# A change to a kernel

A Trainium2 kernel in raw Bass. Each change is traced through the code before it is run; then its result is given, and at the end why.

## The inputs

From the reference program:

~~~python
D_MODEL = 1024
BATCH = 1
SEQ = 512
DEPTH = 1
N_HEADS_A = 8
HEAD_DIM_A = 64
ROT_DIM = HEAD_DIM_A // 4
ROPE_THETA = 500000.0
N_HEADS_IDX = 8
HEAD_DIM_IDX = 64
TOPK_MAX = 256
Q_BLOCK = 128
N_HEADS_R = 4
HEAD_DIM_RK = 128
HEAD_DIM_RV = 256
RET_CHUNK = 128
RET_THETA = 10000.0
D_FF = 2816
NORM_EPS = 1e-6
NEG = -1e30
SPLIT_SIZES = (
    N_HEADS_A * HEAD_DIM_A,
    N_HEADS_A * HEAD_DIM_A,
    N_HEADS_A * HEAD_DIM_A,
    N_HEADS_IDX * HEAD_DIM_IDX,
    HEAD_DIM_IDX,
    N_HEADS_IDX,
    N_HEADS_R * HEAD_DIM_RK,
    N_HEADS_R * HEAD_DIM_RK,
    N_HEADS_R * HEAD_DIM_RV,
    N_HEADS_R * HEAD_DIM_RV,
    D_MODEL,
    D_MODEL,
)
D_IN = sum(SPLIT_SIZES)
D_MIX = D_MODEL
NSA_HEADS = 8
NSA_KV_GROUPS = 2
NSA_HEAD_DIM = 64
NSA_HPG = NSA_HEADS // NSA_KV_GROUPS
CMP_BLOCK = 32
CMP_STRIDE = 16
CMP_HIDDEN = 256
SLC_BLOCK = 64
SLC_TOPK = 8
WINDOW = 512
FORCE_SCORE = 1e4
GLA_HEADS = 4
GLA_DK = 64
GLA_DV = 128
GLA_GATE_RANK = 16
GLA_TAU = 16.0
def setup_inputs(seed=0):
    out = dict(first_inputs(seed))
    for name, value in second_inputs(seed + 1).items():
        if name != "x":
            out[name + "_2"] = value
    return out
def setup_inputs(seed=0):
    import zlib
    import numpy as np
    out = dict(_drawn_inputs(seed))
    spreads = {}
    factors = {'b_ada': 4.107,
     'norm1_w': 7.286,
     'gn_w': 8.0,
     'norm2_w': 7.428,
     'nsa_q_norm_2': 8.0,
     'nsa_k_norm_2': 8.0,
     'cmp_pos_k_2': 8.0,
     'cmp_pos_v_2': 2.724,
     'gla_b_gate_2': 2.895,
     'conv_b_2': 4.06,
     'gla_out_norm_2': 2.957}
    for name, (base, spread) in spreads.items():
        noise = np.random.default_rng([zlib.crc32(name.encode()), seed]).standard_normal(out[name].shape)
        drawn = base * np.exp(spread * noise) if base else spread * noise
        out[name] = __import__('jax').numpy.asarray(drawn.astype(out[name].dtype))
    for name, factor in factors.items():
        out[name] = (out[name] * factor).astype(out[name].dtype)
    return out
~~~

## The kernel

This version passes the check below. Parts that the changes do not touch are left out, as marked.

~~~python
import numpy as np
import concourse.bass as bass
from concourse import mybir
from contextlib import ExitStack
S, D, P, T = 512, 1024, 128, 4
FF = 2816
NEG = -1e30
GONE = -3e38
def const_columns():
    f = np.float32
    p = np.arange(P)
    tri = np.where(p[None, :] <= p[:, None], 0.0, NEG)
# ... lines 13 to 19 left out
    after = (same & (p[:, None] > p[None, :])).astype(f)
    half = (p[:, None] // 64 == np.arange(2)[None, :]).astype(f)
# ... lines 22 to 32 left out
    ks = 128 ** -0.5
# ... lines 34 to 51 left out
    def block(key, w, rows, cols, kt=2, first=0, among=None, start=0):
# ... lines 53 to 97 left out
    def mark(self, *events):
        self.n += 1
        for ev in events:
            assert self.known or ev not in self.at, ev
            assert not self.known or self.at[ev] == self.n, ev
            self.at[ev] = self.n
        return self.sem, 1
    def of(self, event):
        return self.sem, (self.at[event] if self.known else 1)
# ... lines 107 to 113 left out
    def wait_ge(self, sem, value):
        if value > self.seen.get(sem.name, 0):
            self.seen[sem.name] = value
            self.eng.wait_ge(sem, value)
# ... lines 118 to 123 left out
class Weave:
    def __init__(self, ticks, begin):
        self.ticks, self.begin, self.k, self.due, self.sides = ticks, begin, 0, [], []
    def steps(self, name):
        while self.k < len(self.ticks) and self.ticks[self.k][0] == name:
            self.begin(self.k)
            yield self.ticks[self.k][1]
            self.k += 1
            self.run(self.k)
            for entry in list(self.sides):
                if self.k % entry[1] == 0 and next(entry[0], "end") == "end":
                    self.sides.remove(entry)
# ... lines 136 to 139 left out
    def after(self, n, f):
        self.due.append((self.k + n, f))
# ... lines 142 to 145 left out
    def finish(self):
        self.settle()
        for entry in list(self.sides):
            for _ in entry[0]:
                self.settle()
            self.sides.remove(entry)
        self.settle()
def schedule(chunks):
    place = {(c[0], c[1]): i for i, c in enumerate(chunks)}
    ticks = []
    def tok(key, nj):
# ... lines 157 to 163 stand in the diff
        ticks.extend((name, (t, n, j), place[keys[n], j], t == T - 1) for t, (n, j) in order)
# ... lines 165 to 168 left out
        ticks.extend((key, (None, k), place[key, k], True) for k in range(16))
        ticks.extend((key, (t, k), place[key, k], t == T - 1) for t in range(T) for k in range(16, 22))
# ... lines 171 to 177 stand in the diff
    tok("ap1", 2)
    tok("rp0", 4)
    for key in ("rp1", "wo0", "wo1"):
        tile(key, [key], 4, 2)
    up("up")
    down("dn")
# ... lines 184 to 191 stand in the diff
    down("2dn")
    sums = {i for i, c in enumerate(chunks) if c[0].startswith("ada")}
# ... lines 194 to 196 left out
    avail, at, slot, before = [(v, None) for v in range(NH)], NP, {}, {}
    hi_at, done, load_at = ([[] for _ in ticks] for _ in range(3))
    lows, used, load = [], set(range(NP)), NP + NR
    for k, (name, what, i, last) in enumerate(ticks):
# ... lines 201 to 234 left out
def program(nc, x_in, cst_in, prm_in, bc_in, brow_in, wst, out):
    f32, f32r = mybir.dt.float32, mybir.dt.float32r
    ALU, ACT, AX = mybir.AluOpType, mybir.ActivationFunctionType, mybir.AxisListType
    MUL, ADD, SUB, MAX, MIN = ALU.mult, ALU.add, ALU.subtract, ALU.max, ALU.min
# ... lines 239 to 241 left out
    place, ticks, hi_at, done_at, load_at, slot, before = schedule(chunks)
# ... lines 243 to 246 left out
    with ctx:
# ... lines 248 to 251 left out
        X = sb("X", [P, T, D])
# ... lines 253 to 260 left out
        BC = sb("BC", [P, D])
# ... lines 262 to 266 left out
        ST = sb("ST", [P, 640])
# ... lines 268 to 270 left out
        XF = X[:, :, :].rearrange("p t d -> p (t d)")
        AFF = AF[:, :, :].rearrange("p a s -> p (a s)")
        ACCF = ACC[:, :, :].rearrange("p t d -> p (t d)")
        bank = [ctx.enter_context(nc.psum_tensor(f"bank{i}", [P, 512], f32)) for i in range(8)]
        dense, small = Count(sem("s_dense")), Count(sem("s_small"))
# ... lines 276 to 291 left out
        def A(o, n):
            return AR[:, o:o + n]
        def tok(t):
            return slice(t * P, (t + 1) * P)
# ... lines 296 to 323 left out
        iqT = XF[:, 0:2048].rearrange("p (j s) -> p j s", j=4)
        ikT = XF[:, 2048:2560]
        MASK = {1: XF[:, 3456:3712], 2: XF[:, 3072:3456], 3: XF[:, 2560:3072]}
        TM = [A(11264 + 512 * i, 512) for i in range(4)]
# ... lines 328 to 338 left out
        va = A(4096, 2048).rearrange("p (t c) -> p t c", t=4)
# ... lines 340 to 345 left out
        TG = [A(512 * i, 512) for i in range(4)]
        sga = A(0, 4096).rearrange("p (t c) -> p t c", t=4)
        sgb = X
# ... lines 349 to 355 left out
        kd = A(2144, 1024).rearrange("p (t c) -> p t c", t=4)
        gv = A(3168, 2048).rearrange("p (t c) -> p t c", t=4)
# ... lines 358 to 360 left out
        qtT = A(7264, 1024).rearrange("p (j s) -> p j s", j=2)
        ktT = A(8288, 1024).rearrange("p (j s) -> p j s", j=2)
# ... lines 363 to 365 left out
        TN = [A(7264 + 512 * i, 512) for i in range(4)]
        GO = [A(10336 + 512 * i, 512) for i in range(4)]
# ... lines 368 to 374 left out
        qT = ACCF.rearrange("p (j s) -> p j s", j=4)
        SQ = [A(10336 + 512 * i, 512) for i in range(4)]
        hid = A(9568, 256)
        hid4 = hid.rearrange("p (k w n) -> p k w n", k=2, w=2)
        kcT = W("gk", 64, 64).rearrange("p (g n) -> p g n", g=2)
        PC = [W("bg"), W("wg")]
        VC = CST[:, o0 + 1536:o0 + 2048]
        vc = VC.rearrange("p (g r d) -> p g r d", g=2, r=4)
        TK = A(9824, 512)
        CW = [(A(6144, 1024), A(9312, 1024)), (A(12896, 1024), BC[:, :]), (AFF[:, 2048:3072], AFF[:, 3072:4096])]
        gl = A(11264, 64)
# ... lines 386 to 391 stand in the diff
            def __init__(self, tag, branches, scr, pt, sbanks, tbanks):
                self.tag, self.scr, self.pt, self.sbanks, self.tbanks = tag, scr, pt, sbanks, tbanks
# ... lines 394 to 402 stand in the diff
            def claim(b):
                if free[b] is not None:
                    on.wait_ge(*free[b])
# ... lines 406 to 411 left out
            def tr(o, a):
                n = a.shape[0]
                return e.transpose(o, a, C("ident")[0:n, 0:n])
            def turn(b, srcs, ready, event):
                on.wait_ge(*ready)
                claim(b)
                for j, s in enumerate(srcs):
                    x = tr(bank[b][:, j * P:(j + 1) * P], s)
                x.then_inc(*small.mark(event))
            def H(k, t):
# ... lines 422 to 424 left out
            def tokens(name, nk, n, lhs, ready, freed, each=lambda t: None):
                per = chunks[place[name, 0]][4]
                for j, t in w.steps(name):
                    i = place[name, j]
                    h, l = split_weights(i)
                    on.wait_ge(*w_lo.of(i))
                    if j == 0:
                        on.wait_ge(*ready(t))
                        claim(t)
                    for q in range(per):
                        k = per * j + q
                        x = mm3(bank[t][:, 0:n], lhs(k, t), (h[:, q, :], l[:, q, :]), k == 0, k == nk - 1)
                    events = [(name, t)] * (k == nk - 1) + [("used", i)] * (t == T - 1)
                    if events:
                        x.then_inc(*dense.mark(*events))
                    if k == nk - 1:
                        free[t] = freed(t)
                        each(t)
            def by_tile(name, keys, nk, lhs, ready, freed, each=lambda t: None, nb=4):
                for t, n, j in w.steps(name):
                    i, b = place[keys[n], j], (t * len(keys) + n) % nb
                    h, l = split_weights(i)
                    on.wait_ge(*w_lo.of(i))
                    if j == 0:
                        on.wait_ge(*ready(t))
                        claim(b)
                    for q in range(2):
                        k = 2 * j + q
                        x = mm3(bank[b][:, :], lhs(k, t), (h[:, q, :], l[:, q, :]), k == 0, k == nk - 1)
                    events = [(name, t, n)] * (k == nk - 1) + [("used", i)] * (t == T - 1)
                    if events:
                        x.then_inc(*dense.mark(*events))
                    if k == nk - 1:
                        free[b] = freed(t, n)
                        if n == len(keys) - 1:
                            each(t)
# ... lines 461 to 475 left out
            def norm_turn(tag, t):
                xn, _ = norm_rows(tag, t)
# ... lines 478 to 501 left out
            def turn_heads(name, t, b, src, ready, n=4):
                turn(b, [src[:, tok(j)] for j in range(n)], ready, ("turn", name, t))
                free[b] = act.of((name, "T", t))
            for k, t in w.steps("iq"):
# ... lines 506 to 511 left out
                if t < T:
                    x = mm3(bank[t][:, :], H(k, t), (h[:, k % 2, :], l[:, k % 2, :]), k == 0, k == 7)
                    events = [("iq", t)] * (k == 7) + [("used", i)] * (t == T - 1 and k % 2 == 1)
                    if events:
# ... lines 516 to 522 stand in the diff
                        x.then_inc(*dense.mark(("ik",), ("used", i)))
# ... lines 524 to 533 left out
            def turn_ik2(t):
                turn(7, [IK[t]], dve.of(("ik", "two", t)), ("turn", "ik", t))
# ... lines 536 to 544 stand in the diff
                    for hp in range(4):
                        on.wait_ge(*act.of(("iq", "T", i)))
# ... lines 547 to 561 left out
            H1 = lambda t: dve.of(("n1", "low", 7))
# ... lines 563 to 610 left out
            def attention(a, query, key, value, ready, vready, extra=None):
                n = len(a.units)
                def turn_part(u, j):
                    i, p = a.units[u][0], 2 * u + j
                    b, src = a.tbanks[p % len(a.tbanks)], a.scr[p % len(a.scr)]
# ... lines 616 to 655 left out
            w.beside(attention(att1, lambda i, h: qaT[64 * (h % 2):64 * (h % 2) + 64, h // 2, tok(i)],
                               lambda part, i, h: kaT[64 * (h % 2):64 * (h % 2) + 64, h // 2, 0:(i + 1) * P],
# ... lines 658 to 667 stand in the diff
            def pairs(name, src, ready):
# ... lines 669 to 733 left out
            down("dn", lambda t, n: dve.of(("dn", t, n)), lambda t: w.after(10, lambda: norm_turn("n3", t)))
# ... lines 735 to 747 stand in the diff
                if t == T - 1:
                    w.after(13, lambda: turn_keys("ks"))
            by_tile("2kv", ["2kv"], 8, H, H3, lambda t, n: act.of(("2kv", t)), after_kv)
            def turn_gl():
                on.wait_ge(*act.of(("2kw", T - 1)))
# ... lines 753 to 755 left out
                x.then_inc(*small.mark(("gl", "turn")))
# ... lines 757 to 761 left out
            pct, state = set(), set()
            def compressed():
# ... lines 764 to 781 left out
                        yield
# ... lines 783 to 793 stand in the diff
                for k in (0, 1):
# ... lines 795 to 805 left out
                yield
# ... lines 807 to 815 stand in the diff
                    on.wait_ge(*dve.of(("kc",)))
                    claim(4)
                    claim(5)
# ... lines 819 to 823 left out
                        free[4 + par] = dve.of(("cadd", i, par))
# ... lines 825 to 835 stand in the diff
            tokens("2kw", 8, 296, H, H3, lambda t: act.of(("2kw", t)), after_kw)
            def decays():
                for _ in range(3):
# ... lines 839 to 848 left out
                for t in range(T):
# ... lines 850 to 858 left out
                    free[5] = act.of(("kd", t))
                    for j in range(2):
                        x = mm(bank[5][:, 256 + 2 * j:258 + 2 * j], l[:, tok(j)], C("half"), True, True)
# ... lines 862 to 868 stand in the diff
                on.wait_ge(*dve.of(("pct", i)))
# ... lines 870 to 874 left out
            def second_attention():
                yield from attention(att2, lambda i, h: qT[64 * (h % 2):64 * (h % 2) + 64, h // 2, tok(i)],
                                     lambda part, i, h: keyed[part][0][64 * (h % 2):64 * (h % 2) + 64, h // 4, 0:(i + 1) * P],
                                     lambda part, kb, h: keyed[part][1][:, kb, 64 * (h // 4):64 * (h // 4) + 64],
                                     lambda i, part: [act.of(("nq", "T", i)), act.of((keyed[part][2], "T", i // 2))],
# ... lines 880 to 893 stand in the diff
                while "attended" not in state:
                    yield
                for t in range(T):
                    on.wait_ge(*act.of(("kt", "T", t)))
                    on.wait_ge(*act.of(("qt", "T", t)))
# ... lines 899 to 933 left out
                    yield
# ... lines 935 to 941 stand in the diff
                        yield
# ... lines 943 to 953 left out
        def scalar_program(e, on):
# ... lines 955 to 974 left out
            def norm_gain(tag, t, used=None):
                full, prev = norm_full(tag, t)
# ... lines 977 to 991 left out
            def heads_out(name, t, b, dst):
                on.wait_ge(*small.of(("turn", name, t)))
                n = dst.shape[1]
                e.activation(dst[:, :, tok(t)], bank[b][:, 0:n * P].rearrange("p (j q) -> p j q", j=n), ACT.Copy).then_inc(*act.mark((name, "T", t)))
# ... lines 996 to 1002 left out
            def features(k):
# ... lines 1004 to 1009 left out
                e.activation(FUL[k % 2], AF[:, k, :], ACT.Identity, scale=gain, bias=shift).then_inc(*act.mark())
                e.activation(Hh[:, k, :], AF[:, k, :], ACT.Identity, scale=gain, bias=shift).then_inc(*act.mark(("n1", "high", k)))
# ... lines 1012 to 1019 left out
            for k, t in w.steps("iq"):
                if t == 1 and k < 7:
                    features(k + 1)
# ... lines 1023 to 1029 stand in the diff
            on.wait_ge(s_prm, 32)
            def ik_rows():
                on.wait_ge(*small.of(("ikrows",)))
                for t in range(T):
# ... lines 1034 to 1040 stand in the diff
                    for h in range(8):
# ... lines 1042 to 1045 left out
                        e.activation(RL[m % 2][:, 0:n], bank[4 + h % 2][:, 0:n], ACT.Relu, scale=0.125).then_inc(*act.mark(("relu", i, h)))
# ... lines 1047 to 1079 left out
            for j, t in w.steps("va"):
# ... lines 1081 to 1087 left out
            def attention(a, extra=None):
# ... lines 1089 to 1101 left out
                for u in range(n + 3):
# ... lines 1103 to 1107 left out
                    if u >= 3:
                        i, hp, br = a.units[u - 3]
                        if hp == 3 and br == a.last:
# ... lines 1111 to 1113 left out
                            e.activation(Ah[:, :, tok(i)], bank[7][:, :].rearrange("p (j q) -> p j q", j=4), ACT.Copy).then_inc(*act.mark((a.tag, "high", i)))
# ... lines 1115 to 1134 stand in the diff
                on.wait_ge(*small.of((name, "turn", t, n)))
                on.wait_ge(*used)
                e.activation(Hh[:, k0:k0 + 4, tok(t)], bank[b][:, :].rearrange("p (j q) -> p j q", j=4), ACT.Copy).then_inc(*act.mark((name, "high", t, n)))
# ... lines 1138 to 1140 left out
            for t, n, j in w.steps("gb1"):
                if j == 3:
                    on.wait_ge(*dense.of(("gb1", t, 0)))
                    e.activation(sgb[:, t, 512:1024], bank[t][:, :], ACT.Sigmoid).then_inc(*act.mark(("gb1", t)))
# ... lines 1145 to 1180 left out
            def down(key, of, last_group, evac):
                def split(k):
                    if k < 2 or k > 21:
                        return
                    s = k % 8
                    on.wait_ge(*dve.of((of, "act", k)))
                    on.wait_ge(*last_group)
                    if k >= 10:
                        on.wait_ge(*dense.of(("used", place[key, k - 8])))
                    e.activation(Hh[:, s, :], ACTV[:, k, :], ACT.Copy).then_inc(*act.mark((key, "high", k)))
# ... lines 1191 to 1200 left out
            def after_dn(t):
                def root():
                    xn, _ = norm_rows("n3", t)
# ... lines 1204 to 1208 left out
                    e.activation(ss, ss, ACT.Sqrt, scale=1.0 / D, bias=C("eps")).then_inc(*act.mark(("last", "root", t)))
# ... lines 1210 to 1213 left out
            def keys_square(name, e_key):
# ... lines 1215 to 1219 left out
                def root():
                    on.wait_ge(*dve.of((name, "sum")))
# ... lines 1222 to 1228 stand in the diff
            for t, _, j in w.steps("2kv"):
                if j == 3:
                    on.wait_ge(*dense.of(("2kv", t, 0)))
# ... lines 1232 to 1235 left out
                    for i in (0, 1):
                        for c in (0, 1):
                            e.activation(d5[:, i, :, c, :], b[:, P * i:P * i + P].rearrange("p (g d) -> p g d", g=2), ACT.Copy).then_inc(*act.mark())
                    e.activation(AFF[:, 2112 + P * t:2112 + P * t + P], b[:, 256:384], ACT.Copy).then_inc(*act.mark())
                    e.activation(vs[:, t, :], b[:, 384:512], ACT.Copy).then_inc(*act.mark(("2kv", t)))
                    if t == T - 1:
                        keys_square("ks", ("2kv", t))
            pct, state = set(), set()
# ... lines 1244 to 1278 left out
            def decays():
# ... lines 1280 to 1283 left out
                for f, kw, ev in ((ACT.Exp, {}, "exp"), (ACT.Ln, {"bias": C("gadd")}, "ln")):
                    for t in range(T):
                        on.wait_ge(*(dve.of(("logit2", t)) if ev == "exp" else act.of(("lexp", t))))
                        e.activation(T2[t][:, 0:256], T2[t][:, 0:256], f, **kw).then_inc(*act.mark(("l" + ev, t)))
                    yield
                on.wait_ge(*small.of(("full", "turn", T - 1, 1)))
                on.wait_ge(*small.of(("comp", 3)))
                for t in range(T):
                    yield
                    on.wait_ge(*small.of(("half", t)))
                    e.activation(dec[:, :, 2 * t:2 * t + 2], bank[5][:, 256:260].rearrange("p (j c) -> p j c", j=2), ACT.Exp, scale=1.0 / 16).then_inc(*act.mark(("dec", t)))
                    e.activation(E1[:, t, :], bank[4][:, 0:256], ACT.Exp, scale=1.0 / 16).then_inc(*act.mark())
                    e.activation(E2[:, t, :], bank[4][:, 0:256], ACT.Exp, scale=-1.0 / 16).then_inc(*act.mark(("e2", t)))
                    e.activation(kd[:, t, :], bank[5][:, 0:256], ACT.Exp, scale=1.0 / 16).then_inc(*act.mark(("kd", t)))
            w.beside(decays())
            for t, _, j in w.steps("2nq"):
# ... lines 1300 to 1306 stand in the diff
                        ss = ST[:, 592 + 8 * t:600 + 8 * t]
# ... lines 1308 to 1314 stand in the diff
            def second_attention():
# ... lines 1316 to 1329 stand in the diff
                while "attended" not in state:
                    yield
                for t in range(T):
# ... lines 1333 to 1344 left out
                    e.activation(ST[:, 48:52], ST[:, 48:52], ACT.Sqrt, scale=1.0 / P, bias=C("eps")).then_inc(*act.mark(("lroot", t)))
                    yield
# ... lines 1347 to 1357 stand in the diff
                        yield
# ... lines 1359 to 1365 stand in the diff
            w.finish()
# ... lines 1367 to 1390 left out
        def vector_program(e, on):
# ... lines 1392 to 1414 left out
            def stt(o, a, s, b, op0, op1, *events):
                return e.scalar_tensor_tensor(out=o, in0=a, scalar=s, in1=b, op0=op0, op1=op1).then_inc(*dve.mark(*events))
            def fold(o, a, op, *events):
                return e.tensor_reduce(o, a, axis=AX.X, op=op).then_inc(*dve.mark(*events))
            def copy(o, a, *events):
                return e.tensor_copy(o, a).then_inc(*dve.mark(*events))
            def recip(o, a, *events):
                return e.reciprocal(o, a).then_inc(*dve.mark(*events))
            def own():
                on.wait_ge(*dve.now())
            def norm_scale(tag, t, ss=None):
                xn, _ = norm_rows(tag, t)
# ... lines 1427 to 1512 left out
            for k, t in w.steps("iq"):
# ... lines 1514 to 1520 left out
                if k == 7 and t < T:
                    on.wait_ge(*act.of(("iq", t)))
                    rope(TM[t].rearrange("p (h d) -> p h d", h=8), 8, *CA(t), ("iq", "roped", t))
            on.wait_ge(s_prm, 32)
            def ik_rows(t):
# ... lines 1526 to 1529 left out
                copy(IK[t][:, 64:128], IK[t][:, 0:64], ("ik", "two", t))
            def ik_out(t):
                on.wait_ge(*small.of(("turn", "ik", t)))
# ... lines 1533 to 1541 stand in the diff
                    for h in range(8):
# ... lines 1543 to 1571 left out
            def rope_full(name, t, tmp, prev):
# ... lines 1573 to 1578 stand in the diff
                own()
                tt(tmp, tmp, TX, ADD, (name, "roped", t))
            for j, t in w.steps("qr"):
                if j == 3:
                    rope_full("qr", t, TA[t % 3], small.of(("turn", "iq", T - 1)) if t < 3 else small.of(("turn", "qr", t - 3)))
            for j, t in w.steps("kr"):
# ... lines 1585 to 1640 left out
            for j, t in w.steps("va"):
# ... lines 1642 to 1644 left out
            def attention(a, mask, mready, coef, cready, extra=None):
# ... lines 1646 to 1658 left out
                def scale(u):
# ... lines 1660 to 1684 left out
            def gate_y(n, t):
                y = Y[:, t, 512 * n:512 * n + 512]
# ... lines 1687 to 1703 stand in the diff
# ... lines 1704 to 1773 left out
                def split(k):
                    if 2 <= k < 22:
                        on.wait_ge(*act.of((key, "high", k)))
                        tt(Hl[:, k % 8, :], ACTV[:, k, :], Hh[:, k % 8, :].bitcast(f32), SUB, (key, "low", k))
# ... lines 1778 to 1802 left out
            def keys(name):
                kb, sq, dup, dst, gain = KEYS[name]
# ... lines 1805 to 1809 left out
                def scale():
# ... lines 1811 to 1834 left out
            def take_gl():
                on.wait_ge(*small.of(("gl", "turn")))
                copy(glT[0:16, :], bank[6][0:16, :], ("gl",))
# ... lines 1838 to 1844 stand in the diff
                        n0, n1 = max(8 * t - half, 0), min(8 * t + 8 - half, 31)
                        a0 = n0 + half - 8 * t
# ... lines 1847 to 1857 left out
            def take_gl():
                on.wait_ge(*small.of(("gl", "turn")))
                copy(glT[0:16, :], bank[6][0:16, :], ("gl",))
            pct, state = set(), set()
            def compressed():
# ... lines 1863 to 1869 stand in the diff
                own()
# ... lines 1871 to 1875 left out
                src, ss = bank[4][0:64, 0:64].rearrange("p (g d) -> p g d", g=1), ST[0:64, 60:61]
# ... lines 1877 to 1892 left out
                copy(TK[0:64, 64:128], TK[0:64, 0:64], ("ck", "two"))
# ... lines 1894 to 1900 stand in the diff
                    p3 = pc.rearrange("p (h n) -> p h n", h=8)
                    on.wait_ge(*small.of(("cscore", i)))
                    if i >= 2:
                        on.wait_ge(*small.of(("pct", i - 2)))
# ... lines 1905 to 1920 left out
                    own()
# ... lines 1922 to 1928 stand in the diff
            for j, t in w.steps("2kw"):
# ... lines 1930 to 1953 left out
            for t, _, j in w.steps("2nq"):
                if j == 3:
# ... lines 1956 to 1959 left out
                    def scale(t=t, t3=t3, ss=ss):
# ... lines 1961 to 1976 left out
                state.add("attended")
# ... lines 1978 to 1987 stand in the diff
                    tt(kd[:, t, :], b[:, 256:512], kd[:, t, :], MUL, ("kd", t))
            def linear():
# ... lines 1990 to 1993 left out
                for t in range(T):
# ... lines 1995 to 2001 left out
                    for c in (0, 1):
# ... lines 2003 to 2011 left out
                        for j in range(2):
                            src = bank[4 + c][:, tok(j)]
# ... lines 2014 to 2090 left out
        def sync_program(e, on):
# ... lines 2092 to 2133 left out
            e.dma_start(CST[:, early:NCST], cst_in[:, early:NCST]).then_inc(s_cst2, 16)
# ... lines 2135 to 2141 stand in the diff
                        t = what[0]
# ... lines 2143 to 2148 left out
                    if (name, what) == ("2kw", (1, 1)):
                        on.wait_ge(*dve.of(("ks", "sum")))
                        compression(1)
                    if (name, what) == ("2kw", (3, 2)):
                        on.wait_ge(*small.of(("ks", "turn", 1)))
# ... lines 2154 to 2173 left out
        def _(eng):
            sync_program(eng, On(eng))
        @blk.scalar
        def _(eng):
            scalar_program(eng, On(eng))
        @blk.vector
        def _(eng):
            vector_program(eng, On(eng))
        @blk.tensor
        def _(eng):
# ... lines 2184 to 2202 left out
    parts = []
    for _, _, w, k, kt, cr in weight_plan():
# ... lines 2205 to 2224 left out
~~~

## The check

Each version is built for the chip and then run in the instruction-level simulator with its race detector on. The run must end, and the outputs must be finite and agree with the reference within bounds. A version can fail by a data race, a semaphore race, a deadlock, NaN or inf, wrong values, a read of memory that it has not written, or a refusal by the build. The simulator fills memory that was never written with NaN and refuses most reads of bytes that still belong to an earlier tile.

## Change 1, to the kernel above

~~~diff
--- before.py
+++ after.py
@@ -157,7 +157,7 @@
         ticks.extend((key, (j, t), place[key, j], t == T - 1) for j in range(nj) for t in range(T))
     def tile(name, keys, nj, lead=4):
         parts = [(n, j) for n in range(len(keys)) for j in range(nj)]
-        order = [(t, p) for t in (0, 1) for p in parts] + [(2, p) for p in parts[:lead]]
+        order = [(t, p) for half in (parts[:2], parts[2:]) for t in (0, 1) for p in half] + [(2, p) for p in parts[:lead]]
         for i, p in enumerate(parts):
             order.append((3, p))
             order += [(2, q) for q in parts[lead + i:lead + i + 1]]
@@ -171,7 +171,12 @@
     for k in range(8):
         ticks.extend(("iq", (k, t), place["iq", k // 2], t == T - 1 and k % 2 == 1) for t in range(T))
         ticks.append(("iq", (k, T), place["ik", 0] if k == 7 else place["iq", k // 2], k == 7))
-    for key in "qr kr vr0 vr1 qa ka va gr0 gr1 ga0 ga1 gb0".split():
+    for key in "qr kr vr0 vr1 qa ka va".split():
+        tok(key, 4)
+    tile("gr0", ["gr0"], 4, 2)
+    tile("gr1", ["gr1"], 4, 2)
+    tile("ga0", ["ga0"], 4, 2)
+    for key in "ga1 gb0".split():
         tok(key, 4)
     tile("gb1", ["gb1"], 4, 2)
     tok("ap0", 2)
@@ -184,8 +189,9 @@
     tile("2kv", ["2kv"], 4, 3)
     tok("2kw", 4)
     tile("2nq", ["2nq"], 4, 2)
-    for key in "2gv 2gqk 2go".split():
-        tok(key, 4)
+    tile("2gv", ["2gv"], 4, 2)
+    tile("2gqk", ["2gqk"], 4, 2)
+    tile("2go", ["2go"], 4, 2)
     tile("2wn", ["2wn0", "2wn1"], 2, 2)
     tile("2wg", ["2wg0", "2wg1"], 2, 2)
     up("2up")
@@ -386,6 +392,7 @@
         hidr = A(9312, 256)
         PCT = CST[:, o0:o0 + 1024].rearrange("p (t c) -> p t c", t=4)
         CV = [A(11264 + 512 * i, 512) for i in range(5)]
+        TURNED = {"ks": (6, 4), "kw": (6, 3)}
         KEYS = {"kw": (AFF[:, 0:512], AFF[:, 512:1024], AFF[:, 1024:2048], kwT, W("gk", 128, 64)),
                 "ks": (AFF[:, 2112:2624], BC[:, 512:1024], AFF[:, 2624:3648], ksT, W("gk", 64, 64))}
         class Attention:
@@ -394,9 +401,9 @@
                 self.units = [(i, hp, br) for i in range(T) for hp in range(4) for br in branches]
                 self.first, self.last = branches[0], branches[-1]
         att1 = Attention("a1", "a", [A(2048 + 512 * i, 512) for i in range(4)] + [A(10240, 512), A(10752, 512), XF[:, 2048:2560]],
-                         [BC[:, 0:512], BC[:, 512:1024], A(12288, 512), A(12800, 512)], [4, 5], [6])
+                         [BC[:, 0:512], BC[:, 512:1024], A(12288, 512), A(12800, 512)], [4, 5], [6, 3])
         att2 = Attention("a2", "sw", [A(10336 + 512 * i, 512) for i in range(4)],
-                         [A(12896, 512), A(13408, 512), BC[:, 0:512], BC[:, 512:1024]], [4, 5], [6])
+                         [A(12896, 512), A(13408, 512), BC[:, 0:512], BC[:, 512:1024]], [4, 5], [6, 3])
         def tensor_program(e, on):
             w = Weave(ticks, lambda k: None)
             free = [None] * 8
@@ -516,7 +523,7 @@
                         x.then_inc(*dense.mark(*events))
                     if k == 7:
                         free[t] = act.of(("iq", t))
-                        w.after(7 + t, lambda t=t: turn_heads("iq", t, 6 + t % 2, TM[t], dve.of(("iq", "roped", t))))
+                        w.after(9 + t, lambda t=t: turn_heads("iq", t, 6 + t % 2, TM[t], dve.of(("iq", "roped", t))))
                 else:
                     x = mm3(bank[T][0:72, :], (h[:, k, :], l[:, k, :]), (Hh[:, k, :], Hl[:, k, :]), k == 0, k == 7)
                     if k == 7:
@@ -536,9 +543,9 @@
                 free[7] = dve.of(("ik", "T", t))
             w.after(1, turn_ik)
             for t in range(T):
-                w.after(4, lambda t=t: turn_ik2(t))
+                w.after(7, lambda t=t: turn_ik2(t))
             def index():
-                for _ in range(10):
+                for _ in range(12):
                     yield
                 for i in (1, 2, 3):
                     n = (i + 1) * P
@@ -658,10 +665,11 @@
                                lambda part, kb, h: va[:, kb, 64 * h:64 * h + 64],
                                lambda i, part: [act.of(("qa", "T", i)), act.of(("ka", "T", i))], lambda i, part: [act.of(("va", i))]), 2)
             for n in (0, 1):
-                tokens(f"gr{n}", 8, 512, H, H1, lambda t, n=n: dve.of((f"gr{n}", t)))
+                by_tile(f"gr{n}", [f"gr{n}"], 8, H, H1, lambda t, _, n=n: dve.of((f"gr{n}", t)), nb=2)
             w.settle()
-            for key in ("ga0", "ga1", "gb0"):
-                tokens(key, 8, 512, H, H1, lambda t, key=key: act.of((key, t)), lambda t, key=key: w.finish() if (key, t) == ("ga0", 0) else None)
+            by_tile("ga0", ["ga0"], 8, H, H1, lambda t, n: act.of(("ga0", t)), lambda t: w.finish() if t == 0 else None, 2)
+            for key in ("ga1", "gb0"):
+                tokens(key, 8, 512, H, H1, lambda t, key=key: act.of((key, t)))
             def turn_pair(name, t, n, src, ready, b):
                 turn(b, [src[:, tok(j)] for j in range(4)], ready, (name, "turn", t, n))
                 free[b] = dve.of((name, "low", t, n))
@@ -735,13 +743,13 @@
             H3 = lambda t: dve.of(("n3", "low", t))
             def turn_keys(name):
                 dup = KEYS[name][2]
-                for u in (0, 1):
-                    turn(6, [dup[:, tok(2 * (2 * u + v) + g)] for g in (0, 1) for v in (0, 1)], dve.of((name, "two")), (name, "turn", u))
-                    free[6] = act.of((name, "T", u))
+                for u, b in enumerate(TURNED[name]):
+                    turn(b, [dup[:, tok(2 * (2 * u + v) + g)] for g in (0, 1) for v in (0, 1)], dve.of((name, "two")), (name, "turn", u))
+                    free[b] = act.of((name, "T", u))
             def turn_full(t, i):
                 src = T0[t]
-                turn(6, [src[:, 256 * i:256 * i + P], src[:, 256 * i + P:256 * i + 256]], act.of(("2kv", t)), ("full", "turn", t, i))
-                free[6] = dve.of(("full", t, i))
+                turn(4 + i, [src[:, 256 * i:256 * i + P], src[:, 256 * i + P:256 * i + 256]], act.of(("2kv", t)), ("full", "turn", t, i))
+                free[4 + i] = dve.of(("full", t, i))
             def after_kv(t):
                 w.after(4 + t, lambda: turn_full(t, 0))
                 w.after(5 + t, lambda: turn_full(t, 1))
@@ -783,11 +791,11 @@
                 free[7] = act.of(("gelu",))
                 yield
                 on.wait_ge(*act.of(("gelu",)))
-                claim(6)
+                claim(2)
                 for j in range(2):
-                    x = tr(bank[6][:, tok(j)], hidr[:, tok(j)])
+                    x = tr(bank[2][:, tok(j)], hidr[:, tok(j)])
                 x.then_inc(*small.mark(("hid",)))
-                free[6] = dve.of(("hid",))
+                free[2] = dve.of(("hid",))
                 yield
                 on.wait_ge(*dve.of(("hid",)))
                 claim(4)
@@ -807,9 +815,9 @@
                 yield
                 yield
                 on.wait_ge(*dve.of(("ck", "two")))
-                claim(6)
-                tr(bank[6][:, 0:64], TK[0:64, 0:P]).then_inc(*small.mark(("kc",)))
-                free[6] = dve.of(("kc",))
+                claim(2)
+                tr(bank[2][:, 0:64], TK[0:64, 0:P]).then_inc(*small.mark(("kc",)))
+                free[2] = dve.of(("kc",))
                 yield
                 for i in range(T):
                     on.wait_ge(*act.of(("nq", "T", i)))
@@ -825,11 +833,11 @@
                     yield
                     yield
                     on.wait_ge(*dve.of(("cprob", i)))
-                    claim(6)
+                    claim(2)
                     for j in (0, 1):
-                        x = tr(bank[6][:, tok(j)], PC[i % 2][:, tok(j)])
+                        x = tr(bank[2][:, tok(j)], PC[i % 2][:, tok(j)])
                     x.then_inc(*small.mark(("pct", i)))
-                    free[6] = dve.of(("pct", i))
+                    free[2] = dve.of(("pct", i))
                     pct.add(i)
                     yield
             w.beside(compressed())
@@ -862,7 +870,7 @@
                     x.then_inc(*small.mark(("half", t)))
             w.beside(decays())
             by_tile("2nq", ["2nq"], 8, H, H3, lambda t, n: act.of(("2nq", t)),
-                    lambda t: w.after(7, lambda: turn_heads("nq", t, 6, TN[t], dve.of(("nq", "roped", t)))))
+                    lambda t: w.after(7, lambda: turn_heads("nq", t, 2, TN[t], dve.of(("nq", "roped", t)))), 2)
             def add_compressed(i):
                 while i not in pct:
                     yield
@@ -880,14 +888,14 @@
                                      lambda i, part: [act.of((keyed[part][3], i))], add_compressed)
                 state.add("attended")
             w.beside(second_attention())
-            tokens("2gv", 8, 512, H, H3, lambda t: act.of(("2gv", t)))
+            by_tile("2gv", ["2gv"], 8, H, H3, lambda t, n: act.of(("2gv", t)), nb=2)
             def turn_two(name, t, src, ready):
-                turn(6, [src[:, tok(j)] for j in range(2)], ready, ("turn", name, t))
-                free[6] = act.of((name, "T", t))
+                turn(2, [src[:, tok(j)] for j in range(2)], ready, ("turn", name, t))
+                free[2] = act.of((name, "T", t))
             def after_gqk(t):
                 w.after(4, lambda: turn_two("qt", t, E1[:, t, :], dve.of(("qt", t))))
                 w.after(5, lambda: turn_two("kt", t, E2[:, t, :], dve.of(("kt", t))))
-            tokens("2gqk", 8, 512, H, H3, lambda t: dve.of(("kd", t)), after_gqk)
+            by_tile("2gqk", ["2gqk"], 8, H, H3, lambda t, n: dve.of(("kd", t)), after_gqk, 2)
             def linear():
                 for _ in range(5):
                     yield
@@ -935,7 +943,7 @@
                     state.add(t)
                     yield
             w.beside(linear())
-            tokens("2go", 8, 512, H, H3, lambda t: act.of(("2go", t)))
+            by_tile("2go", ["2go"], 8, H, H3, lambda t, n: act.of(("2go", t)), nb=2)
             def gated():
                 for i in range(T):
                     while i not in state:
@@ -1023,7 +1031,7 @@
                 if k == 7 and t < T:
                     on.wait_ge(*dense.of(("iq", t)))
                     e.activation(TM[t], bank[t][:, :], ACT.Copy).then_inc(*act.mark(("iq", t)))
-                    w.after(7 + t, lambda t=t: heads_out("iq", t, 6 + t % 2, iqT))
+                    w.after(9 + t, lambda t=t: heads_out("iq", t, 6 + t % 2, iqT))
                 if (k, t) == (7, T):
                     on.wait_ge(*dense.of(("ik",)))
                     e.activation(G[0:72, 0:512], bank[T][0:72, :], ACT.Copy).then_inc(*act.mark(("ik",)))
@@ -1034,7 +1042,7 @@
                     e.activation(IK[t][:, 0:72], bank[6][:, 72 * t:72 * t + 72], ACT.Copy).then_inc(*act.mark(("ikrows", t)))
             w.after(1, ik_rows)
             def index():
-                for _ in range(10):
+                for _ in range(12):
                     yield
                 for i in (1, 2, 3):
                     n = (i + 1) * P
@@ -1115,20 +1123,24 @@
                     yield
             w.beside(attention(att1), 2)
             for n in (0, 1):
-                for j, t in w.steps(f"gr{n}"):
+                for t, _, j in w.steps(f"gr{n}"):
                     if j == 3:
-                        on.wait_ge(*dense.of((f"gr{n}", t)))
+                        on.wait_ge(*dense.of((f"gr{n}", t, 0)))
                         if n:
                             on.wait_ge(*dve.of(("y0", t)))
-                        e.activation(TG[t], bank[t][:, :], ACT.Tanh, scale=0.5).then_inc(*act.mark(("tanh", n, t)))
+                        e.activation(TG[t], bank[t % 2][:, :], ACT.Tanh, scale=0.5).then_inc(*act.mark(("tanh", n, t)))
             w.settle()
-            for key, n, dst in (("ga0", 0, sga), ("ga1", 1, sga), ("gb0", 0, sgb)):
+            for t, _, j in w.steps("ga0"):
+                if j == 3:
+                    if t == 0:
+                        w.finish()
+                        on.wait_ge(*dve.of(("a1", "out", T - 1)))
+                        on.wait_ge(*dve.of(("y1", T - 1)))
+                    on.wait_ge(*dense.of(("ga0", t, 0)))
+                    e.activation(sga[:, t, 0:512], bank[t % 2][:, :], ACT.Sigmoid).then_inc(*act.mark(("ga0", t)))
+            for key, n, dst in (("ga1", 1, sga), ("gb0", 0, sgb)):
                 for j, t in w.steps(key):
                     if j == 3:
-                        if (key, t) == ("ga0", 0):
-                            w.finish()
-                            on.wait_ge(*dve.of(("a1", "out", T - 1)))
-                            on.wait_ge(*dve.of(("y1", T - 1)))
                         on.wait_ge(*dense.of((key, t)))
                         e.activation(dst[:, t, 512 * n:512 * n + 512], bank[t][:, :], ACT.Sigmoid).then_inc(*act.mark((key, t)))
             def pair_high(name, t, n, b, k0, used):
@@ -1222,7 +1234,7 @@
                     e.activation(ss, ss, ACT.Sqrt, scale=1.0 / 64, bias=C("eps")).then_inc(*act.mark((name, "root")))
                 def out_(u):
                     on.wait_ge(*small.of((name, "turn", u)))
-                    e.activation(KEYS[name][3][:, :, 256 * u:256 * u + 256], bank[6][:, :].rearrange("p (g q) -> p g q", g=2), ACT.Copy).then_inc(
+                    e.activation(KEYS[name][3][:, :, 256 * u:256 * u + 256], bank[TURNED[name][u]][:, :].rearrange("p (g q) -> p g q", g=2), ACT.Copy).then_inc(
                         *act.mark((name, "T", u)))
                 w.after(3, root)
                 w.after(13, lambda: [out_(u) for u in (0, 1)])
@@ -1300,7 +1312,7 @@
                 if j == 3:
                     on.wait_ge(*dense.of(("2nq", t, 0)))
                     on.wait_ge(*small.of(("gl", "turn")))
-                    e.activation(TN[t], bank[t][:, :], ACT.Copy).then_inc(*act.mark(("2nq", t)))
+                    e.activation(TN[t], bank[t % 2][:, :], ACT.Copy).then_inc(*act.mark(("2nq", t)))
                     on.wait_ge(*act.now())
                     e.activation(SQ[t], TN[t], ACT.Square).then_inc(*act.mark(("nq", "square", t)))
                     def root(t=t):
@@ -1308,7 +1320,7 @@
                         on.wait_ge(*dve.of(("nq", "sum", t)))
                         e.activation(ss, ss, ACT.Sqrt, scale=1.0 / 64, bias=C("eps")).then_inc(*act.mark(("nq", "root", t)))
                     w.after(2, root)
-                    w.after(7, lambda t=t: heads_out("nq", t, 6, qT))
+                    w.after(7, lambda t=t: heads_out("nq", t, 2, qT))
             def add_compressed(i):
                 while i not in pct:
                     yield
@@ -1316,14 +1328,14 @@
                 yield from attention(att2, add_compressed)
                 state.add("attended")
             w.beside(second_attention())
-            for j, t in w.steps("2gv"):
+            for t, _, j in w.steps("2gv"):
                 if j == 3:
-                    on.wait_ge(*dense.of(("2gv", t)))
-                    e.activation(gv[:, t, :], bank[t][:, :], ACT.Copy).then_inc(*act.mark(("2gv", t)))
-            for j, t in w.steps("2gqk"):
+                    on.wait_ge(*dense.of(("2gv", t, 0)))
+                    e.activation(gv[:, t, :], bank[t % 2][:, :], ACT.Copy).then_inc(*act.mark(("2gv", t)))
+            for t, _, j in w.steps("2gqk"):
                 if j == 3:
-                    w.after(4, lambda t=t: heads_out("qt", t, 6, qtT))
-                    w.after(5, lambda t=t: heads_out("kt", t, 6, ktT))
+                    w.after(4, lambda t=t: heads_out("qt", t, 2, qtT))
+                    w.after(5, lambda t=t: heads_out("kt", t, 2, ktT))
             def linear():
                 for _ in range(5):
                     yield
@@ -1347,11 +1359,11 @@
                     state.add(t)
                     yield
             w.beside(linear())
-            for j, t in w.steps("2go"):
+            for t, _, j in w.steps("2go"):
                 if j == 3:
-                    on.wait_ge(*dense.of(("2go", t)))
+                    on.wait_ge(*dense.of(("2go", t, 0)))
                     on.wait_ge(*small.of(("a2", "close", T - 1)))
-                    e.activation(GO[t], bank[t][:, :], ACT.Silu).then_inc(*act.mark(("2go", t)))
+                    e.activation(GO[t], bank[t % 2][:, :], ACT.Silu).then_inc(*act.mark(("2go", t)))
             def gated():
                 for i in range(T):
                     while i not in state:
@@ -1359,7 +1371,7 @@
                     yield
                     yield
                     yield
-                    pair_high("g", i, 0, 6, 4, dense.of(("2go", T - 1)))
+                    pair_high("g", i, 0, 6, 4, dense.of(("2go", T - 1, 0)))
             w.beside(gated())
             for _ in w.steps("2wn"):
                 pass
@@ -1533,9 +1545,9 @@
                 copy(ikT[:, tok(t)].unsqueeze(1), bank[7][:, 0:P].rearrange("p (j q) -> p j q", j=1), ("ik", "T", t))
             w.after(1, lambda: [ik_rows(t) for t in range(T)])
             for t in range(T):
-                w.after(4, lambda t=t: ik_out(t))
+                w.after(7, lambda t=t: ik_out(t))
             def index():
-                for _ in range(10):
+                for _ in range(12):
                     yield
                 for i in (1, 2, 3):
                     n, acc = (i + 1) * P, MASK[i]
@@ -1573,6 +1585,7 @@
                 v, r2 = bank[t][:, :].rearrange("p (h d) -> p h d", h=4), TX.rearrange("p (h d) -> p h d", h=4)
                 on.wait_ge(*dense.of((name, t)))
                 on.wait_ge(*prev)
+                own()
                 tt(tmp.rearrange("p (h d) -> p h d", h=4), v, C("cr", P * t, P).unsqueeze(1).broadcast_to([P, 4, P]), MUL)
                 tt(r2[:, :, 0:64], v[:, :, 64:128], C("sr", P * t, 64).unsqueeze(1).broadcast_to([P, 4, 64]), MUL)
                 tt(r2[:, :, 64:128], v[:, :, 0:64], C("sr", P * t + 64, 64).unsqueeze(1).broadcast_to([P, 4, 64]), MUL, (name, "read", t))
@@ -1687,17 +1700,19 @@
                 own()
                 stt(y, TG[t], 1.0, y, ADD, MUL, (f"y{n}", t))
             for n in (0, 1):
-                for j, t in w.steps(f"gr{n}"):
+                for t, _, j in w.steps(f"gr{n}"):
                     if j == 3:
                         y = Y[:, t, 512 * n:512 * n + 512]
                         on.wait_ge(*act.of(("tanh", n, t)))
-                        stt(y, bank[t][:, :], 0.5, y, MUL, MUL, (f"gr{n}", t))
+                        stt(y, bank[t % 2][:, :], 0.5, y, MUL, MUL, (f"gr{n}", t))
                         w.after(3 + t, lambda n=n, t=t: gate_y(n, t))
             w.settle()
-            for key in ("ga0", "ga1", "gb0"):
-                for j, t in w.steps(key):
-                    if (key, j, t) == ("ga0", 3, 0):
-                        w.finish()
+            for t, _, j in w.steps("ga0"):
+                if (t, j) == (0, 3):
+                    w.finish()
+            for key in ("ga1", "gb0"):
+                for _ in w.steps(key):
+                    pass
             def pair_low(name, t, n, b, k0):
                 ho = Hh[:, k0:k0 + 4, tok(t)]
                 on.wait_ge(*act.of((name, "high", t, n)))
@@ -1838,7 +1853,7 @@
             def full(t, i):
                 n = "kv"[i]
                 on.wait_ge(*small.of(("full", "turn", t, i)))
-                src = bank[6][:, 0:256].rearrange("p (g a l c) -> p l g a c", g=2, l=8, c=2)
+                src = bank[4 + i][:, 0:256].rearrange("p (g a l c) -> p l g a c", g=2, l=8, c=2)
                 for par in (0, 1):
                     r = slice(64 * par, 64 * par + 64)
                     for half in (0, 1):
@@ -1863,7 +1878,7 @@
                 for _ in range(28):
                     yield
                 on.wait_ge(*small.of(("hid",)))
-                copy(hid, bank[6][:, 0:256], ("hid",))
+                copy(hid, bank[2][:, 0:256], ("hid",))
                 yield
                 e.memset(VC, 0.0).then_inc(*dve.mark())
                 on.wait_ge(*small.of(("cv",)))
@@ -1894,7 +1909,7 @@
                 yield
                 yield
                 on.wait_ge(*small.of(("kc",)))
-                copy(kcT, bank[6][:, 0:64].rearrange("p (g n) -> p g n", g=2), ("kc",))
+                copy(kcT, bank[2][:, 0:64].rearrange("p (g n) -> p g n", g=2), ("kc",))
                 yield
                 for i in range(T):
                     pc, ss = PC[i % 2], ST[:, 8 * (i % 2):8 * (i % 2) + 8]
@@ -1922,7 +1937,7 @@
                     tt(p3, p3, C("cmul", 32 * i, 32).unsqueeze(1).broadcast_to([P, 8, 32]), MUL, ("cprob", i))
                     yield
                     on.wait_ge(*small.of(("pct", i)))
-                    copy(PCT[:, i, :], bank[6][:, 0:256], ("pct", i))
+                    copy(PCT[:, i, :], bank[2][:, 0:256], ("pct", i))
                     pct.add(i)
                     yield
             w.beside(compressed())
@@ -1978,10 +1993,10 @@
             w.beside(second_attention())
             for _ in w.steps("2gv"):
                 pass
-            for j, t in w.steps("2gqk"):
+            for t, _, j in w.steps("2gqk"):
                 if j == 3:
-                    b = bank[t]
-                    on.wait_ge(*dense.of(("2gqk", t)))
+                    b = bank[t % 2]
+                    on.wait_ge(*dense.of(("2gqk", t, 0)))
                     on.wait_ge(*act.of(("kd", t)))
                     stt(E1[:, t, :], b[:, 0:256], 0.125, E1[:, t, :], MUL, MUL, ("qt", t))
                     tt(E2[:, t, :], b[:, 256:512], E2[:, t, :], MUL, ("kt", t))
@@ -2135,7 +2150,7 @@
             e.dma_start(BC[:, :], bc_in[0]).then_inc(s_bc, 16)
             for name in dict.fromkeys(tk[0] for tk in ticks):
                 for what in w.steps(name):
-                    if name == "ga0" and what == (3, 0):
+                    if name == "ga0" and what == (0, 0, 3):
                         on.wait_ge(*small.of(("a1", "value", len(att1.units) - 1)))
                         e.dma_start(BC[:, :], bc_in[1]).then_inc(s_bc, 16)
                     if name == "rp1" and what[2] == 3:
~~~

### Trace

1. Hunks in order.
- `tile` runs t=0,1 in two half passes.
- gr0, gr1, ga0, 2gv, 2gqk and 2go become tiles.
- `TURNED` gives key turns banks (6,4) and (6,3).
- att1 and att2 get `tbanks` [6,3].
- iq turns go from `7 + t` to `9 + t`, ik turns from 4 to 7, index from 10 yields to 12.
- `turn_full` moves to banks 4 and 5.
- hid, kc, pct, nq, qt and kt turns move to bank 2.
- 2nq uses `nb=2`.
- Scalar, vector and sync follow with `bank[t % 2]`, three-part event names and tick `(0, 0, 3)`.
- `rope_full` gains `own()`.

2. Does the new `tile` order complete every part, with t=3 last? For four parts and lead 2 it gives indices 0-3 = (0,p0),(0,p1),(1,p0),(1,p1), then 4-7 = (0,p2),(0,p3),(1,p2),(1,p3). Next come (2,p0),(2,p1),(3,p0),(2,p2),(3,p1),(2,p3),(3,p2),(3,p3). Each part meets t=3 after its t=2, so `("used", i)` at `t == T - 1` is right. Tiles finish at 5, 7, 13, 15. For 2wn, `parts[:2]` is all of n=0; banks `(t*2+n)%4` are 0,1 for t=0 and 2,3 for t=1, disjoint while both are open.

3. Do two banks suffice? With `nb=2`, t=2 claims bank 0 at index 8, after t=0 closed at 5; t=3 claims bank 1 at 10, after 7. At `j == 0`, `claim(b)` waits for the event stored by `free[b] = freed(t, n)`. For gr that is the vector `stt`, which itself waits for tanh, so both readers of bank `t % 2` are done. For 2gqk it is `("kd", t)`, the vector's last read. For ga0, 2gv, 2nq and 2go it is the scalar's read. The positional `2` in the ga0, 2nq and 2gqk calls lands on `nb` after `each`.

4. Names. `by_tile` marks `(name, t, n)`; scalar and vector wait on `("gr0", t, 0)`, `("2gv", t, 0)`, `("2gqk", t, 0)`, and `pair_high` on `("2go", T - 1, 0)`. All printed waiters match. Waiters in left-out lines cannot be checked.

5. Does gr1 block early? Scalar waits for `("y0", t)` at gr1 index 5, tick 21 counted from gr0. `gate_y` is due `3 + t` after gr0 tiles: after 5, 7, 13, 15 that gives 8, 11, 18, 21. Tile 0 needs 8 by 21 and tile 3 needs 21 by 31. No cycle.

6. Does att1 still close consistently at ga0? Tensor calls `w.finish()` from `each(0)`, inside tick (0,0,3); scalar and vector call it in the same tick. Sync stops there for the last a1 value, which tensor issues in that finish. att1 steps every second tick, so `n + 3` = 19 steps take about 38 ticks, while this point is near 37; `finish` drains the rest. During the drain ga0's open tile is in bank 1, and att1 uses 3, 4, 5, 6, 7. Bank 3 was last in va and is not ga0's with `nb=2`. ga1 takes banks 2 and 3 only afterwards, through `claim`.

7. iq timing. The stage has 40 ticks. iq turns fall due at 44, 46, 48, 50 on banks 6, 7, 6, 7; the ik turns all at 47 on bank 7; index starts after 12 yields. At 47 the first ik turn claims bank 7 behind `("iq","T",1)`, which scalar issues at 46. Each further one waits for the vector copy `("ik","T",t)`, issued at 47 in order. qr's first `rope_full` is at tick 52 and needs `("turn","iq",3)`, issued at 50. The loop closes forward only.

8. `own()` in `rope_full` waits for the vector's own earlier marks before TX is rewritten. This extra wait only adds order, and it concerns the vector's own earlier events in program order.

9. Is bank 2 free of open accumulation when compressed uses it? 2kw is still `tokens`, banks 0 to 3 open for 16 ticks, and `claim(2)` in the middle of it would see a stale event. Count from 2kw's start: vector copies hid after `range(28)` yields, so its hid comes at about 29. The tensor-side yields before it are partly left out, but it follows the gelu. 2kw ends at 16, and 2nq onward uses banks 0 and 1. Bank 2 belongs to `turn` users then. nq turns: tiles end at 21, 23, 29, 31, plus 7 gives 28, 30, 36, 38.

10. Could bank 2's mixed users form a cycle? nq turns are evacuated by scalar at the same due ticks; hid, kc and pct by vector within a step or two. An nq turn behind pct(0) waits for the vector copy, which needs only the earlier `("pct", 0)`. Vector's compressed side steps before second attention's later units, being registered first. qt and kt turns fall at 57 to 68, after the printed three-yield pct rhythm should be over; even if not, `claim` orders them. No return edge appears.

11. Banks 4 and 5 for `turn_full`: due `4 + t` and `5 + t`, freed by `("full", t, i)`, and the vector reads `bank[4 + i]`. ks takes banks 6 and 4 at 13 after the last 2kv tile; `claim(4)` waits for the last full. Scalar `out_` reads `TURNED[name][u]`. kw's bank 3 is claimed behind `("2kw", 3)`, and att2's use of 3 follows through `free[3]`. The comp accumulation's bank is not printed; `free[7] = act.of(("gelu",))` points to 7.

12. Does 2go stall scalar? Its first GO now comes at 64 + 5 = 69, formerly 76, and waits `("a2", "close", T - 1)`. att2 has 32 units and scalar runs `n + 3` = 35 steps from tick 33, so it ends near 67. `add_compressed` adds ticks only if pct(i) is late: closes need pct at about 43, 51, 59, 67. pct(0) seems to come in the upper thirties and the rest three ticks apart. So the margin is about two ticks; it holds unless left-out yields add three. GO reuses att2's scratch, and this wait covers it.

13. Earlier 2gv writes: scalar writes `gv` from tick 37 with the dense wait only. Scalar's own decays steps waited for `("full","turn",T-1,1)` earlier. Other tenants of those bytes sit in left-out lines. qtT and ktT overlay TN; the scalar write waits for the qt turn, which tensor issues after the nq turns that read TN.

14. Weighing: no printed line shows a fault. The riskiest new access is bank 2 under compressed and nq, closed by `claim(2)` together with 2nq's `nb=2`. The thinnest margin is step 12's deadlock window, followed by unseen readers of attention's second turn bank, which should follow `a.tbanks[p % len(a.tbanks)]`. The forecast is a pass.

Verdict before the run: it passes the check (chance of passing: 75 in 100).

### Result

The version passed the check. It also gave the right result on a Trainium2 chip.

## Why change 1 passed

A near version failed with a data race:

~~~text
PsumBankConflict: PSUM bank conflict (core 0): PE WRITE(bank2) and the earlier Activation READ(bank2) both use PSUM bank 2, partitions 0-31, and nothing orders them: the earlier instruction is Activation instruction #740 and engine PE is only synchronized with Activation instructions through #738.
Prior Instruction I-2243 : ACT Activation wait:S[s_small]>=424 out=[dt.float32@AR_set+8672:[[13952, 128], [512, 2], [1, 128]]] in=[dt.float32@bank2_set:[[512, 128], [1, 256]], 0, 1, 0] func=ActivationFunctionType.Copy  update:S[s_act]++1
[cut]
~~~

From that version to this one (the hunks that bear on the fault; 6 others are left out):

~~~diff
--- before.py
+++ after.py
@@ -191,5 +192,5 @@
     tile("2gv", ["2gv"], 4, 2)
     tile("2gqk", ["2gqk"], 4, 2)
-    tok("2go", 4)
+    tile("2go", ["2go"], 4, 2)
     tile("2wn", ["2wn0", "2wn1"], 2, 2)
     tile("2wg", ["2wg0", "2wg1"], 2, 2)
@@ -942,5 +944,5 @@
                     yield
             w.beside(linear())
-            tokens("2go", 8, 512, H, H3, lambda t: act.of(("2go", t)))
+            by_tile("2go", ["2go"], 8, H, H3, lambda t, n: act.of(("2go", t)), nb=2)
             def gated():
                 for i in range(T):
@@ -1354,9 +1360,9 @@
                     yield
             w.beside(linear())
-            for j, t in w.steps("2go"):
+            for t, _, j in w.steps("2go"):
                 if j == 3:
-                    on.wait_ge(*dense.of(("2go", t)))
+                    on.wait_ge(*dense.of(("2go", t, 0)))
                     on.wait_ge(*small.of(("a2", "close", T - 1)))
-                    e.activation(GO[t], bank[t][:, :], ACT.Silu).then_inc(*act.mark(("2go", t)))
+                    e.activation(GO[t], bank[t % 2][:, :], ACT.Silu).then_inc(*act.mark(("2go", t)))
             def gated():
                 for i in range(T):
~~~

The place most likely to break is bank 2 while the last `qt` and `kt` turns run. `turn_two` and `heads_out("kt", t, 2, ktT)` now use it. `after_gqk(3)` runs in tick 63 (16 each for 2kw, 2nq, 2gv, 2gqk), so these turns fall due at 67 and 68, inside 2go, which starts at 64.

In the near version, 2go is `tokens("2go", 8, 512, H, H3, ...)`, one bank per t. Tick 66 is (j=0, t=2): it claims bank 2 and opens its sum. Then the qt and kt turns use that bank. At tick 70, (j=1, t=2) writes bank 2 again, and `claim(t)` runs only `if j == 0`, so nothing waits for the scalar's read. The message fits: the Activation copies 256 columns of bank 2 to AR offset 8672 = 8288 + 384, which is `ktT` at t=3. The PE instruction is not printed; it is likely that matmul. PE was synchronized only through #738, and the read is #740.

This version has `by_tile("2go", ..., nb=2)` and `bank[t % 2]`, so 2go stays in banks 0 and 1. The rule, from the PSUM page and the message: two engines on one bank and quadrant need ordering; `claim` gives it only at a tile's opening.

The trace in hindsight. The deciding reasoning is in step 9, which sees that a claim amid an open tile meets a stale event and leaves bank 2 to the turns, and in step 10, which puts the qt and kt turns at 57 to 68. The trace never joins them to 2go's start at 64, and step 14 credits "`claim(2)` together with 2nq's `nb=2`"; the line the near run shows to matter is 2go's `nb=2`. Step 9's "2nq onward uses banks 0 and 1" is too wide: it holds through 2go, while step 2 itself puts 2wn's t=1 in banks 2 and 3. The run settles step 12's deadlock doubt and step 4's unseen waiters for this build. Steps 4, 9, 10, 11, 12, 13 and 14 leaned on left-out lines or estimates.

To carry over. When a PSUM bank is given to delayed side work, add up the ticks to see which later dense stage is running when it falls due, and check that this stage does not hold the same bank open past its one claim.
